# A change to a kernel

A Trainium2 kernel in raw Bass for eight cores. Each change is traced through the code before it is run; then its result is given, and at the end why.

## The inputs

From the reference program:

~~~python
D_MODEL = 1024
BATCH = 8
SEQ = 2048
DEPTH = 1
DEC_BATCH = 128
DEC_SEQ = 8
PAST_LEN = 16384
MIX_WIDTH = D_MODEL
A_WIDTH = MIX_WIDTH // 2
B_WIDTH = MIX_WIDTH - A_WIDTH
H_A = 4
DK_A = A_WIDTH // H_A
DV_A = A_WIDTH // H_A
H_B = 4
DK_B = B_WIDTH // H_B
DV_B = B_WIDTH // H_B
IN_WIDTH = 4 * A_WIDTH + 4 * B_WIDTH
D_FF = 2816
CONV_W = 3
CHUNK = 64
ROPE_BASE = 10000.0
EPS = 1e-6
F32 = jnp.float32
def setup_inputs(seed: int = 0) -> dict:
    key = jax.random.key(seed)
    ks = jax.random.split(key, 20)
    nrm = jax.random.normal
    return {
        "x_prompt": nrm(ks[0], (BATCH, SEQ, D_MODEL), F32),
        "x_sample": nrm(ks[1], (DEC_BATCH, DEC_SEQ, D_MODEL), F32),
        "state_hgrn": 0.3 * nrm(ks[2], (DEPTH, DEC_BATCH, H_A, DK_A, DV_A), F32),
        "state_ret": 0.3 * nrm(ks[3], (DEPTH, DEC_BATCH, H_B, DK_B, DV_B), F32),
        "state_conv": nrm(ks[4], (DEPTH, DEC_BATCH, CONV_W - 1, 2 * D_FF), F32),
        "w_norm1": 1.0 + 0.02 * nrm(ks[5], (DEPTH, D_MODEL), F32),
        "w_in": nrm(ks[6], (DEPTH, D_MODEL, IN_WIDTH), F32) * D_MODEL ** -0.5,
        "hgrn_lb": 0.1 * nrm(ks[7], (DEPTH + 1, A_WIDTH), F32),
        "hgrn_norm_w": 1.0 + 0.02 * nrm(ks[8], (DEPTH, DV_A), F32),
        "ret_norm_w": 1.0 + 0.02 * nrm(ks[9], (DEPTH, DV_B), F32),
        "w_out": nrm(ks[10], (DEPTH, MIX_WIDTH, D_MODEL), F32) * MIX_WIDTH ** -0.5,
        "w_norm2": 1.0 + 0.02 * nrm(ks[11], (DEPTH, D_MODEL), F32),
        "w_ffn_in": nrm(ks[12], (DEPTH, D_MODEL, 2 * D_FF), F32) * D_MODEL ** -0.5,
        "conv_w": nrm(ks[13], (DEPTH, CONV_W, 2 * D_FF), F32) * CONV_W ** -0.5,
        "conv_b": 0.02 * nrm(ks[14], (DEPTH, 2 * D_FF), F32),
        "w_ffn_out": nrm(ks[15], (DEPTH, D_FF, D_MODEL), F32) * D_FF ** -0.5,
        "w_norm_f": 1.0 + 0.02 * nrm(ks[16], (D_MODEL,), F32),
    }
~~~

## The kernel

This version passes the check below. Parts that the changes do not touch are left out, as marked.

~~~python
import contextlib
import numpy as np
import ml_dtypes
import concourse.bass as bass
import concourse.mybir as mybir
from concourse.bass_utils import run_bass_kernel_spmd
F32 = mybir.dt.float32
BF16 = mybir.dt.bfloat16
AF = mybir.ActivationFunctionType
ALU = mybir.AluOpType
AX = mybir.AxisListType
EPS = 1e-6
NT = 17
# ... lines 14 to 18 left out
class Mem:
    def __init__(self, nc, base=16640, limit=229312):
        self.nc, self.off, self.limit, self.n = nc, base, limit, 0
    def alloc(self, name, shape, dtype):
        off = (self.off + 31) // 32 * 32
        self.n += 1
        t = self.nc.alloc_sbuf_tensor_at("%s_%d" % (name, self.n), list(shape), dtype, offset=off)
        self.off = off + int(np.prod(shape[1:])) * mybir.dt.size(dtype)
        assert self.off <= self.limit, (name, self.off, self.limit)
        return t
class Own:
    def __init__(self, sem):
        self.sem, self.n = sem, 0
    def mark(self, ins):
        ins.then_inc(self.sem, 1)
        self.n += 1
        return self.n
def build_program():
    nc = bass.Bass("TRN2", target_bir_lowering=False)
    def din(name, shape, dt=F32):
        return nc.dram_tensor(name, list(shape), dt, kind="ExternalInput").ap()
# ... lines 40 to 47 stand in the diff
    w_fi_d = din("w_fi", [128, 22, 2048])
    w_fo_d = din("w_fo", [128, 22, 1024])
    small_d = din("small", [128, 64])
    tab_d = din("tab", [128, 32])
    convw_d = din("convw", [128, 4 * 44])
    wnf_d = din("wnf", [128, 1024])
    rope_d = din("rope", [NT, 128, 192])
    cbf_d = din("cbf", [128, 388], BF16)
    idf_d = din("idf", [128, 128])
    y_d = dout("y", [NT * 128, 1024])
# ... lines 58 to 65 stand in the diff
    mem = Mem(nc)
    x1_off = mem.off + 4096
    X = [mem.alloc("X", [128, 1024], F32) for _ in range(4)]
    small = mem.alloc("small", [128, 64], F32)
    tab = mem.alloc("tab", [128, 32], F32)
    convw = mem.alloc("convw", [128, 176], F32)
    cbf = mem.alloc("cbf", [128, 388], BF16)
    cst = mem.alloc("cst", [128, 32], F32)
    st = mem.alloc("st", [128, 16], F32)
    carry = mem.alloc("carry", [128, 2, 44, 2], F32)
    zeros = mem.alloc("zeros", [128, 128], F32)
    E = [mem.alloc("E", [128, 8], F32) for _ in range(2)]
    ES = mem.alloc("ES", [128, 4, 16], F32)
    mv = [mem.alloc("mv", [128, 64], F32) for _ in range(2)]
# ... lines 80 to 84 left out
    mem.off = s_off + 4096
    h2_off = mem.off
    h2T = mem.alloc("h2T", [128, 4, 8, 128], BF16)
    w01_off = mem.off
    W01 = mem.alloc("W01", [128, 2, 8, 2, 128], BF16)
    ra_off = (mem.off + 31) // 32 * 32
    Win = nc.alloc_sbuf_tensor_at("RA_win", [128, 8, 8, 512], BF16, offset=ra_off)
    Wout = nc.alloc_sbuf_tensor_at("RA_wout", [128, 8, 1024], BF16, offset=ra_off + 65536)
    Wfi = nc.alloc_sbuf_tensor_at("RA_wfi", [128, 20, 8, 2, 128], BF16, offset=ra_off)
    mem.off = ra_off + 81920
    r1_off = (mem.off + 31) // 32 * 32
# ... lines 96 to 102 stand in the diff
    rt = [mem.alloc("rt", [128, 8, 128], BF16) for _ in range(2)]
    qtok = mem.alloc("qtok", [128, 4, 128], BF16)
    Sin = [mem.alloc("Sin", [128, 8, 128], F32) for _ in range(2)]
    Sinb = mem.alloc("Sinb", [128, 8, 128], BF16)
    qz = [mem.alloc("qz", [128, 1088], BF16) for _ in range(2)]
    vblk = mem.alloc("vblk", [128, 4, 128], BF16)
    r1_end = mem.off
    mem.off = r1_off
    actT = mem.alloc("actT", [128, 22, 512], BF16)
    actS = mem.alloc("actS", [128, 22, 128], BF16)
    mem.off += 1024
    cc = [mem.alloc("cc", [128, 512], F32) for _ in range(3)]
    sgl = [mem.alloc("sgl", [128, 512], BF16) for _ in range(2)]
    hl = mem.alloc("hl", [128, 3, 4], F32)
    mem.off = r2_off = (max(r1_end, mem.off) + 31) // 32 * 32
    qkT = mem.alloc("qkT", [128, 2, 8, 128], BF16)
    ktok = [mem.alloc("ktok", [128, 8, 128], BF16) for _ in range(2)]
    vv = [mem.alloc("vv", [128, 8, 128], BF16) for _ in range(2)]
    sg = [mem.alloc("sg", [128, 8, 128], BF16) for _ in range(3)]
# ... lines 122 to 125 left out
    mem.off = sS_off + 2048
# ... lines 127 to 136 left out
    mem.off = r2_off
    Wfo = mem.alloc("Wfo", [128, 22, 1024], BF16)
    mem.off = max(r2_end, mem.off)
    scR = [mem.alloc("scR", [128, 11, 32], F32) for _ in range(2)]
    xj = mem.alloc("xj", [128, 1024], BF16)
    mem.off = x1_off
    extS = [mem.alloc("extS", [128, 160], F32) for _ in range(2)]
    ccS = [mem.alloc("ccS", [128, 128], F32) for _ in range(2)]
    sglS = mem.alloc("sglS", [128, 128], BF16)
    mem.off = h2_off
    qk32 = mem.alloc("qk32", [128, 2, 8, 128], F32)
    mem.off = scm_off
    kT1 = mem.alloc("kT1", [128, 4, 128], BF16)
    mem.off = h2s_off
    idf = mem.alloc("idf", [128, 128], F32)
    mem.off = w01_off
    rtf = [mem.alloc("rtf", [128, 4, 128], F32) for _ in range(2)]
# ... lines 154 to 171 left out
    identb, maskP, maskS, vmask = cbf[:, 0:128], cbf[:, 128:256], cbf[:, 256:384], cbf[:, 384:388]
    wn1b, wn2b = over(small[:, 0:8], 8), over(small[:, 8:16], 8)
    nwa, nwb = small[:, 16:17], small[:, 17:18]
    c0, c1, nc1, mhalf = cst[:, 0:4], cst[:, 4:8], cst[:, 8:12], cst[:, 12:13]
    def tile_of(i):
        return 16 if i == 0 else i - 1
    def pos(k):
        return 0 if k == 16 else k + 1
    def par(i):
        return 1 if i == 0 else 0
    def gset(i):
# ... lines 183 to 190 stand in the diff
        return sum(len(UNITS[j]) for j in UNITS if j <= i)
    FBANK, QBANK = (A, B, C), (D, O0, O1)
    def fbank(i):
        return FBANK[i] if i < 3 else A
    def qbank(i):
        return QBANK[i] if i < 3 else D
    def qkbank(i):
        return S1 if i < 2 else B
    def ogbank(k):
        return C if k < 15 else D
    def sample_ft(st_, c):
        return 22 * (st_ - 2) + c if st_ >= 2 else -1
    DOWN = [[0, 1, 2, 3], [4, 5, 6, 7], [8, 9, 10, 11], [12, 16, 13, 14, 15]]
    DORD = [n for tl in DOWN for n in tl]
    XS2 = (2, 3, 0)
    with contextlib.ExitStack() as stack:
        def sem(name):
# ... lines 208 to 214 stand in the diff
        l_wfo = [sem("l_wfo%d" % i) for i in range(3)]
        l_sin, o_sin = [sem("l_sin%d" % i) for i in range(2)], [sem("o_sin%d" % i) for i in range(2)]
        l_sc, o_sc = [sem("l_sc%d" % i) for i in range(2)], [sem("o_sc%d" % i) for i in range(2)]
        o_x1 = [sem("o_x1_%d" % i) for i in range(4)]
        o_h2, l_h2, o_s, o_nc = sem("o_h2"), sem("l_h2"), sem("o_s"), sem("o_nc")
        l_r = [sem("l_r%d" % i) for i in range(3)]
        o_y = [sem("o_y%d" % i) for i in range(3)]
        own_a, own_d, own_p = sem("own_a"), sem("own_d"), sem("own_p")
        p_init, d_cst, a_cst = sem("p_init"), sem("d_cst"), sem("a_cst")
        a_sq, p_rs, a_xn, t_xn, d_hT = sem("a_sq"), sem("p_rs"), sem("a_xn"), sem("t_xn"), sem("d_hT")
        t_f, t_q, t_rk, t_va, t_vb, t_ga, t_gb = (sem("t_f"), sem("t_q"), sem("t_rk"), sem("t_va"), sem("t_vb"),
                                                  sem("t_ga"), sem("t_gb"))
        a_th, a_ff, a_kk, d_qT, d_kT, d_rope, p_rp = (sem("a_th"), sem("a_ff"), sem("a_kk"), sem("d_qT"), sem("d_kT"),
                                                      sem("d_rope"), sem("p_rp"))
        t_kT, t_qk, a_ktok, a_qk = sem("t_kT"), sem("t_qk"), sem("a_ktok"), sem("a_qk")
        a_va, a_vb, a_ga, a_gb = sem("a_va"), sem("a_vb"), sem("a_ga"), sem("a_gb")
        t_rq, t_q32, d_q32 = sem("t_rq"), sem("t_q32"), sem("d_q32")
        t_sc, d_scm = sem("t_sc"), sem("d_scm")
        t_o, t_u, d_S, p_S, p_Sb = sem("t_o"), sem("t_u"), sem("d_S"), sem("p_S"), sem("p_Sb")
        a_osq, d_mv, p_mv, d_nm, a_on, d_og = (sem("a_osq"), sem("d_mv"), sem("p_mv"), sem("d_nm"), sem("a_on"),
                                               sem("d_og"))
        t_og, a_ogT, t_y, d_x1 = sem("t_og"), sem("a_ogT"), sem("t_y"), sem("d_x1")
        a_sq2, p_rs2, a_xn2, t_xn2, d_h2 = sem("a_sq2"), sem("p_rs2"), sem("a_xn2"), sem("t_xn2"), sem("d_h2")
        a_sinb, d_qz, d_vb, t_so, a_so, t_us, d_us, p_sn, a_sn = (
            sem("a_sinb"), sem("d_qz"), sem("d_vb"), sem("t_so"), sem("a_so"), sem("t_us"), sem("d_us"), sem("p_sn"),
            sem("a_sn"))
        t_up, a_cv, a_cy, d_cv, p_cv, a_sgl, d_act = (sem("t_up"), sem("a_cv"), sem("a_cy"), sem("d_cv"), sem("p_cv"),
                                                      sem("a_sgl"), sem("d_act"))
        t_us2, p_ext, a_ext, a_cvs, d_cvs, p_nc, a_sgs, d_acs = (sem("t_us2"), sem("p_ext"), sem("a_ext"), sem("a_cvs"),
                                                                 sem("d_cvs"), sem("p_nc"), sem("a_sgs"), sem("d_acs"))
        t_dn, d_dn, a_ysq, p_yrs, d_y = sem("t_dn"), sem("d_dn"), sem("a_ysq"), sem("p_yrs"), sem("d_y")
        block = stack.enter_context(nc.Block())
        def sync(e):
            def load_x(i):
# ... lines 249 to 271 stand in the diff
                e.wait_ge(d_x1, k + 1)
                e.dma_start(out=x1_d[k], in_=X[xslot(k)][:]).then_inc(o_x1[xslot(k)], 16)
                n_x1[xslot(k)] += 1
            def store_h2(k):
                if 4 <= k < 16:
                    e.wait_ge(d_h2, k + 1)
                    e.dma_start(out=h2_d[k], in_=h2st[:].rearrange("p k t -> p (k t)")).then_inc(o_h2, 16)
            load_x(0)
            e.dma_start(out=small[:], in_=small_d).then_inc(l_small, 16)
            e.dma_start(out=cbf[:], in_=cbf_d).then_inc(l_cbf, 16)
# ... lines 282 to 297 stand in the diff
                    store_x1(k1)
                for u in units(i - 1):
                    store_sin(u)
                if i + 2 <= 17:
                    if k1 >= 0:
                        e.wait_ge(a_xn2, k1 + 1)
                        e.wait_ge(o_x1[xslot(k1)], 16 * n_x1[xslot(k1)])
                    else:
# ... lines 306 to 312 stand in the diff
                        load_sin(u + 2)
# ... lines 314 to 321 stand in the diff
                e.dma_start(out=nhp_d[h] if h < 4 else nrp_d[h - 4], in_=S[:, h, :]).then_inc(o_s, 16)
            store_x1(15)
            store_h2(15)
            store_x1(16)
            e.wait_ge(o_s, 16 * 8)
            e.dma_start(out=wnf[:], in_=wnf_d).then_inc(l_wnf, 16)
            def load_sc(q):
                if q >= 2:
                    e.wait_ge(o_sc[q % 2], 16)
                e.dma_start(out=scR[q % 2][:].rearrange("p f r -> p (f r)"), in_=sc_d[:, q * 352:(q + 1) * 352]
# ... lines 332 to 351 left out
            for s in range(4):
# ... lines 353 to 368 left out
                for n in DOWN[s]:
                    e.wait_ge(d_y, r + 1)
                    e.dma_start(out=y_d[n * 128:(n + 1) * 128, :], in_=X[XS2[r % 3]][:]).then_inc(o_y[r % 3], 16)
                    if r + 3 < NT:
# ... lines 373 to 377 left out
            for i in range(3):
                e.wait_ge(o_y[i], 16 * ((NT - i + 2) // 3))
            e.wait_ge(o_nc, 16)
        def pool(e):
# ... lines 382 to 419 left out
            def rp(i):
                e.wait_ge(d_rope, i + 1)
# ... lines 422 to 438 left out
            def esc(u):
                h, j = u // 2, 8 * (u % 2)
                if h < 4:
                    e.wait_ge(d_us, u + 1)
                    e.tensor_tensor(out=Sin[u % 2][:], in0=Sin[u % 2][:], in1=over(ES[:, h, j:j + 8], 8), op=ALU.mult
# ... lines 444 to 448 left out
            for i in range(2, 17):
# ... lines 450 to 452 left out
                for u in units(i - 1):
# ... lines 454 to 544 left out
                        e.tensor_copy(out=sc3, in_=ex3[:, :, 8:10]).then_inc(p_nc, 1)
                    if s == 0:
                        tail(c)
                for n in DOWN[s]:
                    yrs(r)
                    r += 1
        def tensor(e):
            def T1(i):
                e.wait_ge(a_xn, i + 1)
                if i >= 1:
                    e.wait_ge(d_hT, i)
                if i >= 3:
                    e.wait_ge(d_S, i - 2)
                if i >= 4:
                    e.wait_ge(d_us, units_thru(i - 2))
                for k in range(8):
                    ins = e.transpose(out=eighthb(S0, k), in_=xn[:, k * 128:(k + 1) * 128], identity=identb)
                ins.then_inc(t_xn, 1)
            def Pf(i):
                e.wait_ge(l_win[FA], 16)
                e.wait_ge(d_hT, i + 1)
                if i >= 3:
                    e.wait_ge(a_gb, i)
                for h in range(4):
                    for k in range(8):
                        ins = e.matmul(quarter(fbank(i), h), lhsT=Win[:, FA, k, h * 128:(h + 1) * 128], rhs=hT[i % 3][:, k, :],
                                       start=k == 0, stop=k == 7)
                ins.then_inc(t_f, 1)
            def Pq(i):
# ... lines 574 to 580 stand in the diff
                                       start=k == 0, stop=k == 7)
                ins.then_inc(t_q, 1)
            def rowproj(bk, m, i):
                e.wait_ge(l_win[m], 16)
                for k in range(8):
                    ins = e.matmul(bank(bk), lhsT=hT[i % 3][:, k, :], rhs=Win[:, m, k, :], start=k == 0, stop=k == 7)
                return ins
            def Pr(i):
                if i == 0:
                    e.wait_ge(a_th, 2)
                elif i < 3:
                    e.wait_ge(d_rope, i)
# ... lines 593 to 607 left out
            def Pvb(i):
                e.wait_ge(d_rope, i + 1 if i >= 2 else 3)
# ... lines 610 to 612 left out
            def Pga(i):
                e.wait_ge(d_rope, i + 1 if i >= 2 else 3)
# ... lines 615 to 622 left out
            def PkT(i):
                e.wait_ge(d_kT, i + 1)
                e.wait_ge(d_qT, i + 1)
                if i >= 1:
                    e.wait_ge(a_ktok, i)
                if i >= 2:
                    e.wait_ge(a_so, units_thru(i))
# ... lines 630 to 643 left out
            def q32T():
                e.wait_ge(l_idf, 16)
                e.wait_ge(d_rope, 2)
                e.wait_ge(d_hT, 3)
                e.wait_ge(a_qk, 2)
                for h in range(4):
                    e.transpose(out=quarter(S0, h), in_=qk32tok[:, 0, h, :], identity=idf[:])
                    ins = e.transpose(out=quarter(S1, h), in_=qk32tok[:, 1, h, :], identity=idf[:])
                ins.then_inc(t_q32, 1)
            def Psc(i):
                e.wait_ge(d_qT, i + 1)
                e.wait_ge(d_kT, i + 1)
                e.wait_ge(a_qk, i + 1)
                e.wait_ge(d_q32, 1)
                if i >= 1:
                    e.wait_ge(d_scm, i)
                if i >= 2:
                    e.wait_ge(d_us, units_thru(i))
                    if i + 1 < NT:
                        e.wait_ge(d_hT, i + 2)
                if i >= 3:
                    e.wait_ge(d_h2, i - 2)
                for h in range(8):
                    if i == 0:
                        lk, rq = kTS[:, h, :], qTS[:, h, :]
                    elif i == 1:
                        lk, rq = qk32[:, 1, h, :], qk32[:, 0, h, :]
                    else:
                        lk, rq = qkT[:, 1, h, :], qkT[:, 0, h, :]
                    ins = e.matmul(quarter(S0 + h // 4, h % 4), lhsT=lk, rhs=rq, start=True, stop=True)
                ins.then_inc(t_sc, 1)
            def Po(k):
                e.wait_ge(d_scm, k + 2)
                e.wait_ge(a_va, k + 2)
# ... lines 678 to 681 left out
                else:
                    e.wait_ge(d_qT, 3)
# ... lines 684 to 688 left out
            def Pu(k):
                e.wait_ge(a_ktok, k + 2)
# ... lines 691 to 702 left out
            def Pog(k):
# ... lines 704 to 706 left out
                elif k == 15:
                    e.wait_ge(a_ktok, 17)
# ... lines 709 to 721 left out
                for j in range(8):
                    ins = e.matmul(bank(O0 + hf), lhsT=ogT[:, j, :], rhs=Wout[:, j, hf * 512:(hf + 1) * 512],
                                   start=j == 0, stop=j == 7)
                ins.then_inc(t_y, 1)
            def so(u):
                h = u // 2
                e.wait_ge(d_scm, 1)
                e.wait_ge(a_vb, 1)
                e.wait_ge(d_qz, u + 1)
                e.wait_ge(a_sinb, u + 1)
                if u == 0:
# ... lines 733 to 741 stand in the diff
                    ins = e.matmul(ov, lhsT=qz[u % 2][:, j * 128:(j + 1) * 128], rhs=Sinb[:, j, :], start=False, stop=j == 7)
                ins.then_inc(t_so, 1)
            def su(u, i):
                h = u // 2
                e.wait_ge(d_vb, h + 1)
                e.wait_ge(a_ktok, 1)
                e.wait_ge(p_rp, 1)
                e.wait_ge(d_hT, min(i + 2, NT))
                if i >= 3:
                    e.wait_ge(d_h2, i - 2)
                if u >= 1:
                    e.wait_ge(d_us, u)
                for gi in range(2):
                    p0 = 64 * (u % 2) + 32 * gi
                    e.matmul(bank(S0 + gi), lhsT=ktok[1][p0:p0 + 32, h, :], rhs=vblk[p0:p0 + 32].rearrange("p j v -> p (j v)"),
                             start=True, stop=True).then_inc(t_us, 1)
# ... lines 758 to 765 left out
            Pqk(0)
            PkT(0)
            Pr(2)
            Pqk(1)
            PkT(1)
            q32T()
            for i in range(2):
                Pva(i)
                Pvb(i)
            Psc(0)
            for i in range(2):
                Pga(i)
                Pgb(i)
            for i in range(2, 17):
                k, k1 = i - 2, i - 3
# ... lines 781 to 787 stand in the diff
                Pu(k)
                if i > 2:
                    Pq(i)
                Pva(i)
                Pvb(i)
                if k1 >= 0:
                    T2(k1)
                if i + 1 < NT:
                    T1(i + 1)
                Pga(i)
                Pgb(i)
                for u in units(i)[1:]:
                    so(u)
                Pog(k)
# ... lines 802 to 808 stand in the diff
            def tail(c):
                if c == 0:
                    Psc(16)
                elif c == 1:
                    Po(15)
                    Pu(15)
                elif c == 2:
                    T2(14)
                elif c == 4:
                    Pog(15)
# ... lines 819 to 893 left out
        def scalar(e):
# ... lines 895 to 938 left out
            def ktx(i):
# ... lines 940 to 942 left out
                e.activation(out=ktok[par(i)][:, 0:4, :].rearrange("p h d -> p (h d)"), in_=bankb(D)[:, 0:512], func=AF.Copy
                             ).then_inc(a_ktok, 1)
# ... lines 945 to 955 left out
            def osq(k):
# ... lines 957 to 959 left out
                else:
                    e.wait_ge(a_so, 16)
# ... lines 962 to 993 left out
            def sox(u):
                r0 = 64 * (u % 2)
                e.wait_ge(t_so, u + 1)
                e.activation(out=oS[r0:r0 + 64, u // 2, :], in_=PS[r0:r0 + 64, D * 512:D * 512 + 128], func=AF.Copy).then_inc(a_so, 1)
            def cast(u):
                e.wait_ge(l_sin[u % 2], 16 * (u // 2 + 1))
                if u >= 1:
                    e.wait_ge(t_so, u)
                e.activation(out=Sinb[:], in_=Sin[u % 2][:], func=AF.Copy).then_inc(a_sinb, 1)
            def rets(u):
                if u >= 8:
                    e.wait_ge(d_us, u + 1)
                    e.activation(out=Sin[u % 2][:], in_=Sin[u % 2][:], func=AF.Copy, scale=float(GAM[u // 2 - 4] ** 8)
                                 ).then_inc(a_sn, 1)
# ... lines 1008 to 1013 left out
            e.wait_ge(d_cst, 4)
            for i in range(3):
                thx(i)
                ffx(i)
            for i in range(2):
                qkx(i)
                ktx(i)
            for i in range(2):
                vax(i)
                vbx(i)
            for i in range(2):
                gax(i)
                gbx(i)
            cast(0)
            for i in range(2, 17):
                k, k1 = i - 2, i - 3
                if k1 >= 0:
# ... lines 1031 to 1037 stand in the diff
                    rets(u)
                if i + 1 < NT:
                    sqx(i + 1)
                if k1 >= 0:
                    xn2x(k1)
                osq(k)
                if i + 1 < NT:
                    xnx(i + 1)
                vax(i)
                onx(k)
                vbx(i)
                for u in units(i)[1:]:
                    cast(u)
                gax(i)
                gbx(i)
                for u in units(i)[1:]:
                    sox(u)
                ogTx(k)
                ktx(i)
                qkx(i)
                for u in units(i + 1)[:1]:
                    cast(u)
            def tail(c):
# ... lines 1061 to 1068 stand in the diff
                elif c == 2:
                    onx(15)
                elif c == 3:
                    osq(16)
                elif c == 4:
                    ogTx(15)
                elif c == 5:
                    onx(16)
                elif c == 6:
                    sq2(15)
                elif c == 7:
# ... lines 1080 to 1153 left out
        def vector(e):
            own = Own(own_d)
            def hTx(i):
# ... lines 1157 to 1159 left out
                e.tensor_tensor(out=hT[i % 3][:], in0=heads(bankb(S0), 8), in1=wn1b, op=ALU.mult).then_inc(d_hT, 1)
            marks = {}
            def scan(i):
                if i >= 1:
                    e.wait_ge(d_qT, i)
# ... lines 1165 to 1184 left out
            def recip(i, a):
                e.wait_ge(own_d, marks["P"])
                marks["R%d" % a] = own.mark(e.reciprocal(out=ff[:, 2 * a:2 * a + 2, :], in_=Pc[:, 2 * a:2 * a + 2, :]))
            def qTx(i):
# ... lines 1189 to 1193 left out
                    e.wait_ge(t_sc, i)
                dst = (qTS[:, 0:4], qk32[:, 0, 0:4])[i] if i < 2 else qkT[:, 0, 0:4]
                e.tensor_tensor(out=dst, in0=src, in1=Pc[:], op=ALU.mult).then_inc(d_qT, 1)
            def kTx(i):
                e.wait_ge(a_kk, i + 1)
                e.wait_ge(own_d, marks["R1"])
                if i >= 3:
                    e.wait_ge(t_kT, i)
                    e.wait_ge(t_sc, i)
                if i == 1:
                    e.tensor_tensor(out=qk32[:, 1, 0:4], in0=th[:], in1=ff[:], op=ALU.mult)
# ... lines 1205 to 1214 stand in the diff
                    cs = tb[:, 0, :].rearrange("p (o d) -> p o d", o=1).broadcast_to([128, 2 * ng, 64])
                    sn = tb[:, 1, :].rearrange("p (o d) -> p o d", o=1).broadcast_to([128, ng, 64])
                    ns = tb[:, 2, :].rearrange("p (o d) -> p o d", o=1).broadcast_to([128, ng, 64])
                    e.tensor_tensor(out=t0.rearrange("p g (f d) -> p (g f) d", f=2),
                                    in0=src4[:, g0:g0 + ng].rearrange("p g f d -> p (g f) d"), in1=cs, op=ALU.mult)
                    e.tensor_tensor(out=t1[:, :, 0:64], in0=src4[:, g0:g0 + ng, 1, :], in1=ns, op=ALU.mult)
                    return e.tensor_tensor(out=t1[:, :, 64:128], in0=src4[:, g0:g0 + ng, 0, :], in1=sn, op=ALU.mult)
                if i == 1:
                    for a in range(2):
                        k = own.mark(rot(rtf[0][:], rtf[1][:], 4 * a, 4))
                        e.wait_ge(own_d, k)
                        k = own.mark(e.tensor_tensor(out=qk32tok[:, a], in0=rtf[0][:], in1=rtf[1][:], op=ALU.add))
                        e.wait_ge(own_d, k)
                rot(rt[0][:], rt[1][:], 0, 8).then_inc(d_rope, 1)
# ... lines 1229 to 1243 left out
            def stats(k):
# ... lines 1245 to 1249 left out
                k_ = own.mark(e.tensor_reduce(out=m[:, 0:4], in_=o2, axis=AX.X, op=ALU.add))
# ... lines 1251 to 1255 left out
                k_ = own.mark(e.tensor_reduce(out=m[:, 8:16], in_=sq[:], axis=AX.X, op=ALU.add))
# ... lines 1257 to 1285 left out
                    dst = h2S[:]
                e.tensor_tensor(out=dst, in0=heads(bankb(S1), 8), in1=wn2b, op=ALU.mult).then_inc(d_h2, 1)
            def upre(u):
                h, hv = u // 2, u % 2
                if u == 0:
                    e.wait_ge(a_qk, 1)
                    e.wait_ge(d_qT, 1)
                    e.wait_ge(a_vb, 1)
                    e.wait_ge(p_init, 1)
                if u >= 2:
                    e.wait_ge(t_so, u - 1)
                qd = qz[hv][:].rearrange("p (j t) -> p j t", t=136)[:, :, 64 * hv:64 * hv + 8]
                e.tensor_copy(out=qd, in_=qTS[:, h, 64 * hv:64 * hv + 64].rearrange("p (j t) -> p j t", t=8)).then_inc(d_qz, 1)
                if hv == 0:
                    if u >= 2:
                        e.wait_ge(t_us, 2 * u)
                    e.tensor_tensor(out=vblk[:], in0=vv[1][:, h:h + 1, :].broadcast_to([128, 4, 128]), in1=over(vmask, 4),
                                    op=ALU.mult).then_inc(d_vb, 1)
            def uadd(u):
                e.wait_ge(a_sinb, u + 1)
                for gi in range(2):
                    Sf = Sin[u % 2][:, 4 * gi:4 * gi + 4].rearrange("p j v -> p (j v)")
                    e.wait_ge(t_us, 2 * u + gi + 1)
                    ins = e.tensor_tensor(out=Sf, in0=bank(S0 + gi), in1=Sf, op=ALU.add)
                ins.then_inc(d_us, 1)
            e.wait_ge(l_small, 16)
            e.wait_ge(p_init, 1)
# ... lines 1313 to 1318 left out
                hTx(i)
            for i in range(3):
                scan(i)
                recip(i, 0)
                recip(i, 1)
                qTx(i)
                kTx(i)
            for i in range(3):
                ropex(i)
            q32()
            e.wait_ge(l_cbf, 16)
            e.wait_ge(l_tab, 16)
            mask(0)
            upre(0)
            for i in range(2, 17):
                k, k1 = i - 2, i - 3
                for u in units(i - 1):
                    uadd(u)
                if k1 >= 0:
                    x1x(k1)
                mask(i - 1)
                if i > 2:
                    scan(i)
                    recip(i, 0)
                    ropex(i)
                Sadd(k)
                stats(k)
                if i > 2:
                    recip(i, 1)
                nm(k)
                if i > 2:
                    qTx(i)
                    kTx(i)
                ogx(k)
                if k1 >= 0:
                    h2x(k1)
                if i + 1 < NT:
                    hTx(i + 1)
                for u in units(i + 1):
# ... lines 1358 to 1365 stand in the diff
                elif c == 1:
                    Sadd(15)
                    stats(15)
                elif c == 2:
                    h2x(14)
                    nm(15)
                elif c == 3:
                    ogx(15)
                    stats(16)
                elif c == 4:
# ... lines 1376 to 1380 left out
                    h2x(15)
                elif c == 10:
                    x1x(16)
                elif c == 12:
                    h2x(16)
            def product(f):
                j, c = f // 2, (f % 44) // 2
                e.wait_ge(a_sgl, j + 1)
                e.wait_ge(p_cv, f + 1)
                if f == 1:
                    e.wait_ge(t_gb, 17)
                    e.wait_ge(t_qk, 17)
                    e.wait_ge(t_us, 32)
                if f == 41:
                    e.wait_ge(o_sin[0], 16 * 8)
                    e.wait_ge(o_sin[1], 16 * 8)
                if c == 0 and f >= 44:
                    e.wait_ge(t_dn, 2 * sum(len(DOWN[x]) for x in range(f // 44)))
                e.tensor_tensor(out=actT[:, c, :], in0=cc[f % 3][:], in1=sgl[j % 2][:], op=ALU.mult).then_inc(d_act, 1)
            def products(q):
                e.wait_ge(a_sgs, q // 2 + 1)
                e.wait_ge(d_cvs, q + 1)
                e.tensor_tensor(out=actS[:, q // 2, :], in0=ccS[q % 2][:], in1=sglS[:], op=ALU.mult).then_inc(d_acs, 1)
            def yx(r):
                xs = X[XS2[r % 3]]
                if r == 0:
                    e.wait_ge(l_wnf, 16)
# ... lines 1408 to 1468 left out
def _consts():
    bf = ml_dtypes.bfloat16
    s = np.arange(128)
    ident = np.eye(128, dtype=np.float32)
# ... lines 1473 to 1475 left out
    cbf = np.concatenate([ident, maskP, maskS, vmask], axis=1).astype(bf)
    half = 64
    inv = (1.0 / (np.float32(10000.0) ** (np.arange(half, dtype=np.float32) / np.float32(half)))).astype(np.float32)
    rope = np.zeros((NT, 128, 3, 64), dtype=np.float32)
    for gi in range(NT):
        p = (gi * 128 + s) if gi < 16 else (PAST_LEN + (s % 8))
        ang = (p.astype(np.float32)[:, None] * inv[None, :]).astype(np.float32).astype(np.float64)
        rope[gi, :, 0], rope[gi, :, 1], rope[gi, :, 2] = np.cos(ang), np.sin(ang), -np.sin(ang)
    tab = np.zeros((128, 32), dtype=np.float32)
# ... lines 1485 to 1489 left out
    return cbf, rope.reshape(NT, 128, 192), tab, ident
FT_ORDER = [p * 22 + c for c in range(22) for p in (1, 0)]
_CACHE = {}
def kernel(x_prompt, x_sample, state_hgrn, state_ret, state_conv, w_norm1, w_in, hgrn_lb,
# ... lines 1494 to 1499 left out
    cbf, rope, tab, ident = _CACHE["consts"]
    small = np.zeros((128, 64), dtype=f32)
    small[:, 0:8] = np.asarray(w_norm1[0], f32).reshape(8, 128).T
    small[:, 8:16] = np.asarray(w_norm2[0], f32).reshape(8, 128).T
    small[:, 16] = np.asarray(hgrn_norm_w[0], f32)
    small[:, 17] = np.asarray(ret_norm_w[0], f32)
    small[:, 18:22] = np.asarray(hgrn_lb[0], f32).reshape(4, 128).T
    small[:, 22:26] = np.asarray(hgrn_lb[1], f32).reshape(4, 128).T
    convw = np.zeros((128, 176), dtype=f32)
    for jj in range(3):
        convw[:, jj * 44:(jj + 1) * 44] = np.asarray(conv_w[0, jj], f32).reshape(44, 128).T
    convw[:, 132:176] = np.asarray(conv_b[0], f32).reshape(44, 128).T
    wnf = np.ascontiguousarray(np.broadcast_to(np.asarray(w_norm_f, f32)[None, :], (128, 1024)))
    win = np.asarray(w_in[0], f32).reshape(8, 128, 4096)
    win = np.stack([win[:, :, c:c + 512].transpose(1, 0, 2).reshape(128, 4096) for c in WIN_COLS], axis=0)
    wout = np.ascontiguousarray(np.asarray(w_out[0], f32).reshape(8, 128, 1024).transpose(1, 0, 2).reshape(128, 8192))
    wfi = np.ascontiguousarray(np.asarray(w_ffn_in[0], f32).reshape(8, 128, 2, 22, 128).transpose(1, 3, 0, 2, 4).reshape(128, 22, 2048))
    wfo = np.ascontiguousarray(np.asarray(w_ffn_out[0], f32).reshape(22, 128, 1024).transpose(1, 0, 2))
    shared = {
        "w_in": win, "w_out": wout, "w_fi": wfi, "w_fo": wfo,
        "small": small, "tab": tab, "convw": convw, "wnf": wnf, "rope": rope, "cbf": cbf, "idf": ident,
    }
    in_maps = []
    for c in range(8):
# ... lines 1524 to 1531 stand in the diff
    res = run_bass_kernel_spmd(nc, in_maps, core_ids=list(range(8)))
    R = res.results
    y_prompt = np.stack([R[c]["y"][:2048] for c in range(8)], axis=0)
    y_sample = np.concatenate([R[c]["y"][2048:].reshape(16, 8, 1024) for c in range(8)], axis=0)
# ... lines 1536 to 1543 stand in the diff
    return (y_prompt.astype(f32), y_sample.astype(f32), ha_p.astype(f32), rb_p.astype(f32), cv_p.astype(f32),
            ha_s.astype(f32), rb_s.astype(f32), cv_s.astype(f32))
~~~

## The check

Each version is built for the chip and then run in the instruction-level simulator with its race detector on. The run must end, and the outputs must be finite and agree with the reference within bounds. A version can fail by a data race, a semaphore race, a deadlock, NaN or inf, wrong values, a read of memory that it has not written, or a refusal by the build. The simulator fills memory that was never written with NaN and refuses most reads of bytes that still belong to an earlier tile.

## Change 1, to the kernel above

~~~diff
--- before.py
+++ after.py
@@ -40,8 +40,7 @@
     def dout(name, shape, dt=F32):
         return nc.dram_tensor(name, list(shape), dt, kind="ExternalOutput").ap()
     x_d = din("x", [NT * 128, 1024])
-    sh_d = din("sh", [16, 4, 128, 128])
-    sr_d = din("sr", [16, 4, 128, 128])
+    ss_d = din("ss", [8, 128, 2048])
     sc_d = din("sc", [128, 44 * 32])
     w_in_d = din("w_in", [8, 128, 4096])
     w_out_d = din("w_out", [128, 8192])
@@ -58,8 +57,7 @@
     nhp_d = dout("nhp", [4, 128, 128])
     nrp_d = dout("nrp", [4, 128, 128])
     ncp_d = dout("ncp", [128, 88])
-    nhs_d = dout("nhs", [16, 4, 128, 128])
-    nrs_d = dout("nrs", [16, 4, 128, 128])
+    nss_d = dout("nss", [8, 128, 2048])
     ncs_d = dout("ncs", [128, 44 * 32])
     x1_d = nc.dram_tensor("x1s", [NT, 128, 1024], F32).ap()
     h2_d = nc.dram_tensor("h2s", [16, 128, 1024], BF16).ap()
@@ -96,7 +94,7 @@
     mem.off = r1_off
     xn = mem.alloc("xn", [128, 1024], BF16)
     hT = [mem.alloc("hT", [128, 8, 128], BF16) for _ in range(3)]
-    rope = [mem.alloc("rope", [128, 3, 64], F32) for _ in range(2)]
+    rope = [mem.alloc("rope", [128, 3, 64], F32) for _ in range(3)]
     th = mem.alloc("th", [128, 4, 128], F32)
     ff = mem.alloc("ff", [128, 4, 128], F32)
     Pc = mem.alloc("Pc", [128, 4, 128], F32)
@@ -183,8 +181,11 @@
         return 2 if i == 0 else (i - 1) % 2
     def xslot(k):
         return (17 if k == 16 else k + 1) % 4
-    UNITS = {i: [i - 2] for i in range(2, 16)}
-    UNITS[16] = [14, 15]
+    UNITS = {i: [i - 2] for i in range(2, 9)}
+    UNITS[9] = [7, 8]
+    UNITS.update({i: [i - 1] for i in range(10, 15)})
+    UNITS[15] = [14, 15]
+    STEP = {u: i for i in UNITS for u in UNITS[i]}
     def units(i):
         return UNITS[i] if i in UNITS else []
     def units_thru(i):
@@ -208,7 +209,7 @@
             return stack.enter_context(nc.semaphore(name))
         l_small, l_tab, l_convw, l_cbf, l_idf = sem("l_small"), sem("l_tab"), sem("l_convw"), sem("l_cbf"), sem("l_idf")
         l_x = [sem("l_x%d" % i) for i in range(4)]
-        l_rope = [sem("l_rope%d" % i) for i in range(2)]
+        l_rope = [sem("l_rope%d" % i) for i in range(3)]
         l_win = [sem("l_win%d" % i) for i in range(8)]
         l_wout, l_wnf = sem("l_wout"), sem("l_wnf")
         l_wfi = [sem("l_wfi%d" % i) for i in range(10)]
@@ -249,23 +250,21 @@
                 e.dma_start(out=X[i % 4][:], in_=x_d[tile_of(i % 17) * 128:tile_of(i % 17) * 128 + 128, :]
                             ).then_inc(l_x[i % 4], 16)
             def load_rope(i):
-                e.dma_start(out=rope[i % 2][:].rearrange("p a c -> p (a c)"), in_=rope_d[tile_of(i)]
-                            ).then_inc(l_rope[i % 2], 16)
+                e.dma_start(out=rope[i % 3][:].rearrange("p a c -> p (a c)"), in_=rope_d[tile_of(i)]
+                            ).then_inc(l_rope[i % 3], 16)
             def load_sin(u):
                 if u >= 2:
                     e.wait_ge(o_sin[u % 2], 16 * (u // 2))
-                h, j = u // 2, 8 * (u % 2)
-                st_d = sh_d if h < 4 else sr_d
-                e.dma_start(out=Sin[u % 2][:], in_=st_d[j:j + 8, h % 4].rearrange("j d v -> d j v")
+                c = 1024 * (u % 2)
+                e.dma_start(out=Sin[u % 2][:].rearrange("p j v -> p (j v)"), in_=ss_d[u // 2, :, c:c + 1024]
                             ).then_inc(l_sin[u % 2], 16)
             def store_sin(u):
-                h, j = u // 2, 8 * (u % 2)
-                if h < 4:
+                c = 1024 * (u % 2)
+                if u < 8:
                     e.wait_ge(p_sn, u + 1)
                 else:
                     e.wait_ge(a_sn, u - 7)
-                st_d = nhs_d if h < 4 else nrs_d
-                e.dma_start(out=st_d[j:j + 8, h % 4].rearrange("j d v -> d j v"), in_=Sin[u % 2][:]
+                e.dma_start(out=nss_d[u // 2, :, c:c + 1024], in_=Sin[u % 2][:].rearrange("p j v -> p (j v)")
                             ).then_inc(o_sin[u % 2], 16)
             n_x1 = [0] * 4
             def store_x1(k):
@@ -282,16 +281,15 @@
             load_x(1)
             load_x(2)
             e.dma_start(out=tab[:], in_=tab_d).then_inc(l_tab, 16)
-            load_rope(0)
-            load_rope(1)
+            for i in range(3):
+                load_rope(i)
+            load_sin(0)
+            load_sin(1)
             e.dma_start(out=idf[:], in_=idf_d).then_inc(l_idf, 16)
             load_x(3)
             e.dma_start(out=convw[:], in_=convw_d).then_inc(l_convw, 16)
-            load_sin(0)
-            load_sin(1)
-            for i in (2, 3):
-                e.wait_ge(d_rope, i - 1)
-                load_rope(i)
+            e.wait_ge(d_rope, 1)
+            load_rope(3)
             for i in range(2, 17):
                 k1 = i - 3
                 if k1 >= 0:
@@ -306,7 +304,7 @@
                         e.wait_ge(a_xn, 1)
                     load_x(i + 2)
                 if i + 2 <= 16:
-                    e.wait_ge(d_rope, i + 1)
+                    e.wait_ge(d_rope, i)
                     load_rope(i + 2)
                 for u in units(i - 1):
                     if u + 2 <= 15:
@@ -314,8 +312,6 @@
                 if k1 >= 0:
                     store_h2(k1)
             store_x1(14)
-            for u in units(16):
-                store_sin(u)
             store_h2(14)
             e.wait_ge(p_S, 16)
             for h in range(8):
@@ -574,7 +570,7 @@
                 e.wait_ge(l_win[QA], 16)
                 if i >= 3:
                     e.wait_ge(a_ktok, i)
-                    e.wait_ge(a_so, units_thru(i) if i < 16 else 15)
+                    e.wait_ge(a_so, units_thru(i - 1) + min(len(units(i)), 1))
                 for h in range(4):
                     for k in range(8):
                         ins = e.matmul(quarter(qbank(i), h), lhsT=Win[:, QA, k, h * 128:(h + 1) * 128], rhs=hT[i % 3][:, k, :],
@@ -733,9 +729,9 @@
                     e.wait_ge(a_ktok, 2)
                 else:
                     e.wait_ge(a_so, u)
-                    e.wait_ge(a_ktok, u + 2 if u < 15 else 16)
-                if u == 15:
-                    e.wait_ge(d_qT, 17)
+                    e.wait_ge(a_ktok, STEP[u])
+                if u != units(STEP[u])[0]:
+                    e.wait_ge(d_qT, STEP[u] + 1)
                 ov = quarter(D, 0)
                 e.matmul(ov, lhsT=scmS[:, h, :], rhs=vv[1][:, h, :], start=True, stop=False)
                 for j in range(8):
@@ -781,7 +777,8 @@
                 Psc(i - 1)
                 if i > 2:
                     Pf(i)
-                so(units(i)[0])
+                for u in units(i)[:1]:
+                    so(u)
                 if i > 2:
                     Pr(i)
                 Po(k)
@@ -802,7 +799,8 @@
                 PkT(i)
                 Pqk(i)
                 Py(k, 0)
-                su(units(i)[0], i)
+                for u in units(i)[:1]:
+                    su(u, i)
                 Py(k, 1)
                 for u in units(i)[1:]:
                     su(u, i)
@@ -1031,7 +1029,8 @@
                     sq2(k1)
                 if i > 2:
                     thx(i)
-                sox(units(i)[0])
+                for u in units(i)[:1]:
+                    sox(u)
                 if i > 2:
                     ffx(i)
                 for u in units(i - 1):
@@ -1061,8 +1060,6 @@
                 if c == -1:
                     sq2(14)
                 elif c == 0:
-                    rets(14)
-                    rets(15)
                     xn2x(14)
                 elif c == 1:
                     osq(15)
@@ -1205,10 +1202,10 @@
                 dst = (kTS[:, 0:4], kT1[:])[i] if i < 2 else qkT[:, 1, 0:4]
                 e.tensor_tensor(out=dst, in0=th[:], in1=ff[:], op=ALU.mult).then_inc(d_kT, 1)
             def ropex(i):
-                tb = rope[i % 2]
+                tb = rope[i % 3]
                 src4 = PS[:, B * 512:(C + 1) * 512].rearrange("p (g f d) -> p g f d", f=2, d=64)
                 e.wait_ge(t_rk, i + 1)
-                e.wait_ge(l_rope[i % 2], 16 * (i // 2 + 1))
+                e.wait_ge(l_rope[i % 3], 16 * (i // 3 + 1))
                 if i >= 1:
                     e.wait_ge(p_rp, i)
                 def rot(t0, t1, g0, ng):
@@ -1358,8 +1355,6 @@
                     upre(u)
             def tail(c):
                 if c == -1:
-                    uadd(14)
-                    uadd(15)
                     x1x(14)
                 elif c == 0:
                     mask(16)
@@ -1524,8 +1519,8 @@
         xs = np.concatenate([np.asarray(x_prompt[c], f32), np.asarray(x_sample[16 * c:16 * c + 16], f32).reshape(128, 1024)], axis=0)
         m = dict(shared)
         m["x"] = np.ascontiguousarray(xs)
-        m["sh"] = np.ascontiguousarray(state_hgrn[0, 16 * c:16 * c + 16], dtype=f32)
-        m["sr"] = np.ascontiguousarray(state_ret[0, 16 * c:16 * c + 16], dtype=f32)
+        ss = np.concatenate([np.asarray(state_hgrn[0, 16 * c:16 * c + 16], f32), np.asarray(state_ret[0, 16 * c:16 * c + 16], f32)], axis=1)
+        m["ss"] = np.ascontiguousarray(ss.transpose(1, 2, 0, 3).reshape(8, 128, 2048))
         sc = np.asarray(state_conv[0, 16 * c:16 * c + 16], f32).reshape(16, 2, 44, 128).transpose(3, 2, 0, 1)
         m["sc"] = np.ascontiguousarray(sc[:, FT_ORDER].reshape(128, 44 * 32))
         in_maps.append(m)
@@ -1536,8 +1531,8 @@
     ha_p = np.stack([R[c]["nhp"] for c in range(8)], axis=0)[None]
     rb_p = np.stack([R[c]["nrp"] for c in range(8)], axis=0)[None]
     cv_p = np.stack([R[c]["ncp"].reshape(128, 44, 2).transpose(2, 1, 0).reshape(2, 2 * DFF) for c in range(8)], axis=0)[None]
-    ha_s = np.concatenate([R[c]["nhs"] for c in range(8)], axis=0)[None]
-    rb_s = np.concatenate([R[c]["nrs"] for c in range(8)], axis=0)[None]
+    ns = np.concatenate([R[c]["nss"].reshape(8, 128, 16, 128).transpose(2, 0, 1, 3) for c in range(8)], axis=0)
+    ha_s, rb_s = ns[None, :, 0:4], ns[None, :, 4:8]
     back = np.argsort(FT_ORDER)
     cv_s = np.concatenate([R[c]["ncs"].reshape(128, 44, 16, 2)[:, back].transpose(2, 3, 1, 0).reshape(16, 2, 2 * DFF)
                            for c in range(8)], axis=0)[None]
~~~

### Trace

1. The diff in order.
 - `sh_d`/`sr_d` become `ss_d [8,128,2048]`, and `nhs_d`/`nrs_d` become `nss_d`.
 - `rope` goes from two slots to three.
 - `UNITS` is rescheduled and `STEP` added.
 - `l_rope` becomes three semaphores, and `load_rope` uses `i % 3`.
 - `load_sin`/`store_sin` use the packed tensors.
 - The sync prologue and rope waits move, and the tail stores of `units(16)` go.
 - `Pq` and `so` get new `a_so`, `a_ktok`, `d_qT` thresholds (bank D).
 - `so`, `su`, `sox` take `units(i)[:1]`.
 - Tail `rets(14)`, `rets(15)`, `uadd(14)`, `uadd(15)` go.
 - `ropex` uses `i % 3`.
 - The host packs and unpacks the states.

2. Packing. `ss` is [16, 8, 128, 128], transposed to [8, d, j, v]. `c = 1024 * (u % 2)` selects eight j of 128 v, the same bytes as `st_d[j:j + 8, h % 4]` gave. The output is reshaped to (head, d, j, v), then transposed (2,0,1,3) to (j, head, d, v). Heads 0:4 and 4:8 split correctly.

3. Rope slots. `load_rope(3)` overwrites slot 0 after `d_rope` 1, which is `ropex(0)`. At step i, `load_rope(i + 2)` replaces the data of `i - 1` after `d_rope` i. The last is `load_rope(16)` at i = 14: slot 1, previous tile 13, wait 14. The threshold `16 * (i // 3 + 1)` counts loads 1, 4, 7, 10, 13, 16 as 1 to 6. This is consistent.

4. Space. The r1 group before: xn 2048, hT 6144, rope 1536, th/ff/Pc 6144, rt 4096, qtok 1024, Sin 8192, Sinb 2048, qz 4352, vblk 1024, which is 36608. Now it is 37376. The overlaid group is actT 22528, actS 5632, gap 1024, cc 6144, sgl 2048, hl 48, which is 37424. `r2_off` is therefore unchanged.

5. Overlay inside r1. `Sin[1]` used to end at byte 29184, exactly where `cc[0]` starts. It now ends at 29952, so `cc[0]` shares its last 768 bytes. Does something order the first `cc[0]` write after the `store_sin(15)` DMA read? The printed wait on `o_sin[1]` is at `f == 41` in `product`, which is later. The conversion lines that write `cc` are left out, so this stays a possible data race, reached only in the feed-forward part.

6. Unit schedule: step 2 [0], step 3 [1], ..., step 8 [6], step 9 [7, 8], step 10 [9], ..., step 14 [13], step 15 [14, 15], step 16 none. `units_thru(9)` is 9 and `units_thru(15)` is 16.

7. Bank D thresholds. `Pq(9)` waits for `a_so` 7 + 1 = 8, met by `sox(7)`. `so(8)` waits for `a_so` 8, `a_ktok` 9 (`ktx(0)` to `ktx(8)`) and `d_qT` 10 (`qTx(9)` has read D). `PkT(9)` waits for `a_so` 9. `Pq(16)` waits for 16. These close.

8. Double unit in `su`. `su(8, 9)` waits for `d_us` 8, from `uadd(7)` at vector step 10. That step is reached without `su(8)`, because `hTx(10)` and `ogx(7)` depend on earlier tensor work. `uadd(8)` follows once `su(8)` is done. This closes.

9. Loads against casts. The prefetch cast is at the end of a scalar step: `for u in units(i + 1)[:1]: cast(u)`. The load is issued at sync step i by `for u in units(i-1):` with `load_sin(u + 2)`. Is the load for the cast at the end of scalar step i issued by sync step i?
 - i = 2: `cast(1)`; its load is in the prologue. Met.
 - i = 5: `cast(4)`; sync 5 has `units(4)` = [2] and loads 4. Met.
 - i = 8: `cast(7)`; sync 8 has `units(7)` = [5] and loads 7. Met.
 - i = 9: mid-step `cast(8)`; sync 9 has `units(8)` = [6] and loads 8. Met. The end of step 9 is `units(10)[:1]` = [9], so `cast(9)`. Sync 9 does not load 9. Load 9 comes from u = 7 in `units(9)`, at sync step 10.

10. `cast(9)` waits `e.wait_ge(l_sin[u % 2], 16 * (u // 2 + 1))`, that is `l_sin[1]` at 80. Slot 1 loads are 1, 3, 5, 7, 9, so 80 needs load 9. Can sync step 10 issue it while scalar stands at the end of step 9?
 - Sync 10 begins with `store_x1(7)`, which waits for `d_x1` 8. Vector step 10 can supply it.
 - `store_sin(7)` waits for `p_sn` 8 from the pool engine; part of that loop is left out.
 - `store_sin(8)` takes the other branch, since u is not below 8: `e.wait_ge(a_sn, u - 7)`, so `a_sn` must be 1.
 - `a_sn` is incremented by `rets(8)`, which scalar runs under `for u in units(i - 1)` at step 10.
 - The next sync wait, `e.wait_ge(a_xn2, k1 + 1)`, needs 8, from `xn2x(7)`, also scalar step 10.
 - `load_sin(9)` stands after both.

11. Could scalar pass `cast(9)` another way? The Trainium skill's page on PSUM states that ScalarE's queue is strict FIFO, so `rets(8)` cannot overtake `cast(9)`. The prologue loads only units 0 and 1, and the loop's `load_sin` calls give exactly one load per unit. `l_sin[1]` therefore stops at 64. Scalar waits for sync's load, and sync waits for scalar's `rets(8)`.

12. Contrast with the old schedule. At step 15 the end cast was 14, loaded at sync 15 from `units(14)` = [12]. The second unit 15 was cast inside step 16, with its load at sync 16. Nothing followed the doubled step, so no prefetch cast lagged. Here the doubled step 9 is followed by step 10, whose first unit is cast one step too early for its load. The later doubled step 15 is harmless: `units(16)` is empty, and `cast(15)` has its load at sync 15 from u = 13.

13. Weighing. The circular wait between `cast(9)` and `store_sin(8)` (with `a_xn2` 8 behind it) follows from printed lines on every schedule and stops the run around step 10. The `cc[0]`/`Sin[1]` overlap lies after that point and depends partly on unseen lines. The forecast is a deadlock.

Verdict before the run: it deadlocks (chance of passing: 3 in 100).

### Result

The version deadlocked.

~~~text
DeadlockException: Deadlock detected!
simulate(): machine quiescent with 5 timeline(s) still parked — deadlock:
  Core 0: DVE waits for PE, PE waits for DVE.
  Core 0: DVE is stuck at I-13157 (EventSemaphore, just before kernel.py:1299): t_us (Sem220) is 14 and must be >= 16. PE I-5066 (Matmult, kernel.py:752) would add 1, but comes 272 instructions after I-4794, where PE is stuck; 17 more instructions would add to it.
  Core 0: PE is stuck at I-4794 (EventSemaphore, just before kernel.py:669): d_us (Sem221) is 6 and must be >= 7. DVE I-13163 (TensorTensor, kernel.py:1306) would add 1, but comes 6 instructions after I-13157, where DVE is stuck; 9 more instructions would add to it.
  Core 0: PL is stuck at I-661 (EventSemaphore, just before kernel.py:412): a_sq2 (Sem210) is 6 and must be >= 7. ACT I-10530 (Activation, kernel.py:988) would add 1, but comes 2 instructions after I-10528, where ACT is stuck; 10 more instructions would add to it.
  Core 0: ACT is stuck at I-10528 (EventSemaphore, just before kernel.py:988): d_x1 (Sem209) is 6 and must be >= 7. DVE I-13167 (TensorTensor, kernel.py:1272) would add 1, but comes 10 instructions after I-13157, where DVE is stuck; 10 more instructions would add to it.
  Core 0: SP is stuck at I-222 (EventSemaphore, just before kernel.py:272): d_x1 (Sem209) is 6 and must be >= 7. DVE I-13167 (TensorTensor, kernel.py:1272) would add 1, but comes 10 instructions after I-13157, where DVE is stuck; 10 more instructions would add to it.
~~~

## Trying a fix

DVE's `t_us` 16 is `2 * u` in `upre(8)`, called at the end of vector step 8 because change 1 wrote `UNITS[9] = [7, 8]`. PE supplies 15 and 16 in `su(7, 9)`, behind `Psc(8)`, which waits for `d_us` 7; `uadd(6)` gives it only at vector step 9. ACT, PL and SP wait for DVE. An even second unit is impossible, but `[8, 9]` alone moves the circle: `upre(10)` needs `su(9)`, which needs `uadd(8)` a step later. The prefetched cast after a pair also lacks its load (trace steps 9 to 11). So the unit after a pair must take the late positions, with late `upre` calls after `uadd`. The overlap of trace step 5 is mended by placing the third rope slot after `vblk`.

~~~diff
--- before.py
+++ after.py
@@ -95,5 +95,5 @@
     xn = mem.alloc("xn", [128, 1024], BF16)
     hT = [mem.alloc("hT", [128, 8, 128], BF16) for _ in range(3)]
-    rope = [mem.alloc("rope", [128, 3, 64], F32) for _ in range(3)]
+    rope = [mem.alloc("rope", [128, 3, 64], F32) for _ in range(2)]
     th = mem.alloc("th", [128, 4, 128], F32)
     ff = mem.alloc("ff", [128, 4, 128], F32)
@@ -105,4 +105,5 @@
     qz = [mem.alloc("qz", [128, 1088], BF16) for _ in range(2)]
     vblk = mem.alloc("vblk", [128, 4, 128], BF16)
+    rope.append(mem.alloc("rope", [128, 3, 64], F32))
     r1_end = mem.off
     mem.off = r1_off
@@ -182,11 +183,15 @@
     def xslot(k):
         return (17 if k == 16 else k + 1) % 4
-    UNITS = {i: [i - 2] for i in range(2, 9)}
-    UNITS[9] = [7, 8]
-    UNITS.update({i: [i - 1] for i in range(10, 15)})
+    UNITS = {i: [i - 2] for i in range(2, 10)}
+    UNITS[10] = [8, 9]
+    UNITS.update({i: [i - 1] for i in range(11, 15)})
     UNITS[15] = [14, 15]
     STEP = {u: i for i in UNITS for u in UNITS[i]}
     def units(i):
         return UNITS[i] if i in UNITS else []
+    def early(i):
+        return units(i)[:1] if len(units(i - 1)) < 2 else []
+    def late(i):
+        return units(i)[len(early(i)):]
     def units_thru(i):
         return sum(len(UNITS[j]) for j in UNITS if j <= i)
@@ -571,5 +576,5 @@
                 if i >= 3:
                     e.wait_ge(a_ktok, i)
-                    e.wait_ge(a_so, units_thru(i - 1) + min(len(units(i)), 1))
+                    e.wait_ge(a_so, units_thru(i - 1) + len(early(i)))
                 for h in range(4):
                     for k in range(8):
@@ -731,5 +736,5 @@
                     e.wait_ge(a_so, u)
                     e.wait_ge(a_ktok, STEP[u])
-                if u != units(STEP[u])[0]:
+                if u in late(STEP[u]):
                     e.wait_ge(d_qT, STEP[u] + 1)
                 ov = quarter(D, 0)
@@ -778,5 +783,5 @@
                 if i > 2:
                     Pf(i)
-                for u in units(i)[:1]:
+                for u in early(i):
                     so(u)
                 if i > 2:
@@ -794,5 +799,5 @@
                 Pga(i)
                 Pgb(i)
-                for u in units(i)[1:]:
+                for u in late(i):
                     so(u)
                 Pog(k)
@@ -1030,5 +1035,5 @@
                 if i > 2:
                     thx(i)
-                for u in units(i)[:1]:
+                for u in early(i):
                     sox(u)
                 if i > 2:
@@ -1046,14 +1051,14 @@
                 onx(k)
                 vbx(i)
-                for u in units(i)[1:]:
+                for u in late(i):
                     cast(u)
                 gax(i)
                 gbx(i)
-                for u in units(i)[1:]:
+                for u in late(i):
                     sox(u)
                 ogTx(k)
                 ktx(i)
                 qkx(i)
-                for u in units(i + 1)[:1]:
+                for u in early(i + 1):
                     cast(u)
             def tail(c):
@@ -1332,4 +1337,6 @@
                 for u in units(i - 1):
                     uadd(u)
+                for u in late(i):
+                    upre(u)
                 if k1 >= 0:
                     x1x(k1)
@@ -1352,5 +1359,5 @@
                 if i + 1 < NT:
                     hTx(i + 1)
-                for u in units(i + 1):
+                for u in early(i + 1):
                     upre(u)
             def tail(c):
~~~

At step 11 `uadd(8)` and `uadd(9)` precede `upre(10)`, and `cast(10)` stands after both `rets` calls and `xn2x(8)`, so sync can issue its load first. `cast(11)` finds its load from the same sync step. The r1 group still ends at 37376 bytes, below 37424, and `Sin` regains its old offsets. The third rope slot lies under `sgl[1]`, whose first write likely follows `ropex(14)`. Left-out pool and tail waits are the remaining risk; a pass is likely. Chance of passing: 84 in 100.

The patched version passed the check.

The pass confirms that the moved pair, the late unit 10, the moved `upre` calls and the rope slot leave no cycle or race in the simulator; the patched version was not run on a chip. It cures the fault. It gives up the prefetched cast and early `so` of unit 10, and moves `upre(9)` and `upre(15)` a step later without need. No hunk was tested alone, so that `[8, 9]` by itself would still deadlock is read from the code. The rope hunk's forecast guessed at left-out lines for `sgl[1]`. The remark that an even second unit is impossible holds for `upre` at the place it had in change 1; no later place was tried for it. Of the engines said to wait for DVE, PL does so only through ACT, whose `a_sq2` it awaits.

## Why change 1 failed

An in-order stream may not wait for a result whose producer needs an instruction behind that wait. The rule comes from the code and the message. The earlier kernel doubled only `[14, 15]`: `upre(14)` needed `su(13)` from the preceding step, odd unit 15 skips the wait, and no unit followed. A chip would hang too, which the Trainium skill's hang page lists as unsatisfiable semaphore waits.

The trace in hindsight. The outcome was reached by a different cycle. Steps 9 to 11 decided it and step 12 blamed doubled step 9, but through `cast(9)`. The cycle of steps 9 to 11 stands in the code, yet ACT stopped earlier, at `sq2(6)` of its step 9, so no run reached it.

Step 8, "That step is reached without `su(8)`": vector step 10 is never reached, since `upre(8)` blocks at the end of step 8 and needs `su(7)`. Step 8 also left out `su(8)`'s `d_vb` 5, which `upre(8)` gives only after that blocked wait. `so(8)`'s `d_qz` 9, which step 7 left out, is given before it and holds nothing. Step 7's "These close" is false of `so(8)` all the same: its `d_qT` 10 comes from `qTx(9)`, in vector step 9, which is never reached. Step 10's "Vector step 10 can supply it" fails for the same reason as step 8.

Step 13, "stops the run around step 10": it stops at the end of vector step 8 and the start of tensor step 9.

Step 5's possible race was not run and rested partly on left-out lines. The patched version lacks that overlap: with the third rope slot after `vblk`, `Sin[1]` ends at 29184 again.

To carry over. When a change puts two units in one step of a software pipeline, check every engine's per-unit preparation for a wait on the previous unit's result, with the actual even or odd unit number, since that result may now come from the very step being prepared or a later one.
